# A change to a kernel

A Trainium2 kernel in Tile. Each change is traced through the code before it is run; then its result is given, and at the end why.

## The inputs

From the reference program:

~~~python
D_MODEL = 2048
BATCH = 1
SEQ = 256
DEPTH = 2
N_MIXERS = 2
N_SSD_LAYERS = (DEPTH + 1) // 2
N_DSA_LAYERS = DEPTH // 2
DN_ALPHA = (2.0 * DEPTH) ** 0.25
DN_BETA = (8.0 * DEPTH) ** -0.25
LN_EPS = 1e-5
RMS_EPS = 1e-6
SSD_EXPAND = 2
SSD_D_INNER = SSD_EXPAND * D_MODEL
SSD_HEAD_DIM = 64
SSD_N_HEADS = SSD_D_INNER // SSD_HEAD_DIM
SSD_N_GROUPS = 8
SSD_HEADS_PER_GROUP = SSD_N_HEADS // SSD_N_GROUPS
SSD_D_STATE = 128
SSD_D_CONV = 4
SSD_CHUNK = 256
SSD_CONV_DIM = SSD_D_INNER + 2 * SSD_N_GROUPS * SSD_D_STATE
SSD_IN_DIM = SSD_D_INNER + SSD_CONV_DIM + SSD_N_HEADS
SSD_NORM_GROUP = SSD_D_INNER // SSD_N_GROUPS
DSA_N_HEADS = 32
DSA_HEAD_DIM = 128
DSA_WIDTH = DSA_N_HEADS * DSA_HEAD_DIM
DSA_Q_RANK = 512
DSA_KV_RANK = 256
IDX_N_HEADS = 16
IDX_HEAD_DIM = 64
IDX_TOPK = 256
Q_BLOCK = 128
DSA_IN_DIM = DSA_Q_RANK + DSA_KV_RANK + IDX_HEAD_DIM + IDX_N_HEADS + DSA_WIDTH
kernel_name = 'hybrid_ssd_dsa_deepnorm'
~~~

The reference program's inputs, by name, type and shape:

~~~text
x: float32 [1, 256, 2048]
ssd_w_in: float32 [1, 2048, 10304]
ssd_conv_w: float32 [1, 4, 6144]
ssd_conv_b: float32 [1, 6144]
ssd_dt_bias: float32 [1, 64]
ssd_a_log: float32 [1, 64]
ssd_d_skip: float32 [1, 64]
ssd_norm_g: float32 [1, 4096]
ssd_w_out: float32 [1, 4096, 2048]
dsa_w_in: float32 [1, 2048, 4944]
dsa_q_norm_g: float32 [1, 512]
dsa_kv_norm_g: float32 [1, 256]
dsa_w_uq: float32 [1, 512, 4096]
dsa_w_uk: float32 [1, 32, 256, 128]
dsa_w_uv: float32 [1, 32, 256, 128]
dsa_w_idx_q: float32 [1, 512, 1024]
dsa_w_out: float32 [1, 4096, 2048]
ln_g: float32 [2, 2048]
ln_b: float32 [2, 2048]
~~~

## The kernel

This version passes the check below. Parts that the changes do not touch are left out, as marked.

~~~python
import math
from contextlib import ExitStack
import concourse.bass as bass
import concourse.tile as tile
from concourse import mybir
from concourse.masks import make_identity
from concourse._compat import with_exitstack
F32 = mybir.dt.float32
F32R = mybir.dt.float32r
I32 = mybir.dt.int32
AF = mybir.ActivationFunctionType
ALU = mybir.AluOpType
PSUM = bass.MemoryType.PSUM
P = 128
T = 256
D = 2048
KT = D // P
NG = 8
NH1 = 64
NH2 = 32
NIX = 16
ALPHA = 4.0 ** 0.25
LN_EPS = 1e-5
RMS_EPS = 1e-6
ATT_SCALE = 128.0 ** -0.5
BIG = 1.5e38
GONE = -3.4e38
MAGIC = 1597463007.0
# ... lines 29 to 32 left out
PC_CONV = 0
PC_NORM = 240
PC_SKIP = 272
PC_LNG = 304
PC_LNB = 320
PC_QG = 336
PC_KVG = 340
PC_N = 342
RAW = 3
SPLIT = 4
EARLY = 4
class Unit:
    def __init__(self, src, width, pe):
        self.src, self.width, self.pe = src, width, pe
class Stream:
    def __init__(self, nc, wraw, whi, wlo):
        self.nc, self.wraw, self.whi, self.wlo = nc, wraw, whi, wlo
        self.units, self.starts, self.active = [], {}, []
        self.raws, self.parts = {}, {}
        self.pos = self.ready = 0
        self.limit = 1 << 30
    def add(self, src, width, pe):
        self.units.append(Unit(src, width, pe))
        return len(self.units) - 1
    def side(self, i, gen):
        self.starts.setdefault(i, []).append(gen)
    def load(self, i):
        if i < len(self.units):
            u = self.units[i]
            r = self.wraw.tile([P, 1024], F32, tag="raw", name=f"raw{i}")
            self.nc.sync.dma_start(r[:, :u.width], u.src)
            self.raws[i] = r
    def convert(self, i, eng):
        if i < len(self.units):
            w = self.units[i].width
            r = self.raws.pop(i)
            h = self.whi.tile([P, 1024], F32R, tag="hi", name=f"hi{i}")
            l = self.wlo.tile([P, 1024], F32R, tag="lo", name=f"lo{i}")
            self.nc.scalar.activation(h[:, :w], r[:, :w], AF.Copy)
            eng.tensor_sub(l[:, :w], r[:, :w], h[:, :w].bitcast(F32))
            self.parts[i] = (h, l)
        self.load(i + RAW)
    def convert_to(self, end, eng=None):
        while self.ready < min(end, self.limit):
            self.convert(self.ready, eng or self.nc.vector)
            self.ready += 1
    def run(self, end):
        while self.pos < end:
            i = self.pos
            self.convert_to(i + SPLIT)
            self.units[i].pe(*self.parts.pop(i))
            self.active += [fn(*a) for fn, *a in self.starts.pop(i, [])]
            self.active = [g for g in self.active if next(g, self) is not self]
            self.pos += 1
    def drain(self):
        for g in self.active:
            for _ in g:
                pass
        self.active = []
@with_exitstack
def trunk_kernel(ctx: ExitStack, tc: tile.TileContext, x, xt, w1, wdt, dtp, prm, wo1,
# ... lines 94 to 96 left out
    cpool = ctx.enter_context(tc.tile_pool(name="cpool", bufs=1))
    big = ctx.enter_context(tc.tile_pool(name="big", bufs=1))
    wraw = ctx.enter_context(tc.tile_pool(name="wraw", bufs=RAW))
    whi = ctx.enter_context(tc.tile_pool(name="whi", bufs=SPLIT))
    wlo = ctx.enter_context(tc.tile_pool(name="wlo", bufs=SPLIT))
    dram = ctx.enter_context(tc.tile_pool(name="dram", bufs=1, space=bass.MemoryType.DRAM))
    p_acc = ctx.enter_context(tc.tile_pool(name="p_acc", bufs=3, space=PSUM))
    p_y = ctx.enter_context(tc.tile_pool(name="p_y", bufs=2, space=PSUM))
    p_m = ctx.enter_context(tc.tile_pool(name="p_m", bufs=2, space=PSUM))
    p_s = ctx.enter_context(tc.tile_pool(name="p_s", bufs=1, space=PSUM))
    st = Stream(nc, wraw, whi, wlo)
    v = nc.vector
    def acc_tile(name):
        return p_acc.tile([P, 512], F32, tag="acc", name=name)
    def y_tile(name):
        return p_y.tile([P, 512], F32, tag="y", name=name)
    def m_tile(name):
        return p_m.tile([P, 512], F32, tag="m", name=name)
    def s_tile(name):
        return p_s.tile([P, 512], F32, tag="s", name=name)
    xT = big.tile([P, KT, 2 * T], F32R, tag="A", name="xT")
    scr = big.tile([P, 8192], F32, tag="C", name="scr")
    xr = scr[:, 0:4096].rearrange("p (k t) -> p k t", k=KT)
    w_dt = scr[:, 4096:5120].rearrange("p (k c) -> p k c", k=KT)
    par = cpool.tile([P, PC_N], F32, tag="par", name="par")
    dtb = cpool.tile([NH1, 2], F32, tag="dtb", name="dtb")
    nc.sync.dma_start(xr[:, 0:2, :], xt[:, 0:2, :])
    nc.gpsimd.dma_start(w_dt, wdt)
    nc.sync.dma_start(xr[:, 2:6, :], xt[:, 2:6, :])
    nc.gpsimd.dma_start(xr[:, 6:11, :], xt[:, 6:11, :])
    nc.sync.dma_start(xr[:, 11:16, :], xt[:, 11:16, :])
    nc.gpsimd.dma_start(dtb, dtp)
    nc.gpsimd.dma_start(par, prm)
    ident = cpool.tile([P, P], F32, tag="ident", name="ident")
    make_identity(nc, ident)
    cmask = cpool.tile([P, 384], F32, tag="cmask", name="cmask")
    nc.gpsimd.memset(cmask, 1.0)
    for a, w in ((0, 256), (256, 128)):
        nc.gpsimd.affine_select(out=cmask[:, a:a + w], in_=cmask[:, a:a + w], pattern=[[1, w]],
                                compare_op=ALU.is_ge, fill=0.0, base=0, channel_multiplier=-1)
    sel = cpool.tile([P, 2, 64], F32, tag="sel", name="sel")
    nc.gpsimd.memset(sel, 0.0)
    rowsel = cpool.tile([P, 2, P], F32, tag="rowsel", name="rowsel")
    nc.gpsimd.memset(rowsel, 1.0)
    rstdz = [cpool.tile([P, T], F32, tag=f"rstdz{k}", name=f"rstdz{k}") for k in range(2)]
    for k in range(2):
        nc.gpsimd.memset(sel[:, k, k:k + 1], 1.0 / 512.0)
        nc.gpsimd.affine_select(out=rowsel[:, k, :], in_=rowsel[:, k, :], pattern=[[0, P]],
                                compare_op=ALU.is_equal, fill=0.0, base=-k, channel_multiplier=1)
        nc.gpsimd.memset(rstdz[k], 0.0)
    convh = cpool.tile([P, 240], F32, tag="convh", name="convh")
    yg = [big.tile([P, KT, 2 * T], F32R, tag="B", name="yg0"), None]
    def rsqrt(pool, dst, val, n, w, tag):
        t = pool.tile([n, w], F32, tag=tag, name=tag)
        v.tensor_scalar(t.bitcast(I32), val.bitcast(I32), 1, None, op0=ALU.logical_shift_right)
        v.tensor_scalar(dst.bitcast(I32), t.bitcast(I32), -1, MAGIC, op0=ALU.mult, op1=ALU.add)
        for k in range(3):
            v.tensor_mul(t, dst, dst)
            v.scalar_tensor_tensor(t, t, -0.5, val, op0=ALU.mult, op1=ALU.mult)
            v.scalar_tensor_tensor(dst, t, 1.5, dst, op0=ALU.add, op1=ALU.mult)
            yield
    def rsqrt1(dst, val, t):
        v.tensor_scalar(t.bitcast(I32), val.bitcast(I32), 1, None, op0=ALU.logical_shift_right)
        v.tensor_scalar(dst.bitcast(I32), t.bitcast(I32), -1, MAGIC1, op0=ALU.mult, op1=ALU.add)
        for a in (A0, A1, A2):
            v.tensor_scalar(t, dst, dst, val, op0=ALU.mult, op1=ALU.mult)
            v.scalar_tensor_tensor(dst, t, -3.0 * a * a, dst, op0=ALU.add, op1=ALU.mult)
    def now(gen):
        for _ in gen:
            pass
    ssd = ExitStack()
    sp1 = ssd.enter_context(tc.tile_pool(name="sp1", bufs=1))
    sp2 = ssd.enter_context(tc.tile_pool(name="sp2", bufs=2))
    sp3 = ssd.enter_context(tc.tile_pool(name="sp3", bufs=3))
    acs_d = dram.tile([NH1, T], F32, tag="acs_d", name="acs_d")
    dtk = sp1.tile([P, 2, NH1], F32, tag="dtk", name="dtk")
    ask = sp1.tile([P, 2, NH1], F32, tag="ask", name="ask")
    p_dt = y_tile("p_dt")
    def small(k, n=T):
        return scr[0:NH1, 5120 + T * k:5120 + T * k + n]
    def dt_steps():
        x0, e, s, z, q, dtT, acs = (small(k) for k in range(7))
        an = small(7, 1)
        nc.scalar.activation(x0, p_dt[0:NH1, 0:T], AF.Identity, bias=dtb[:, 0:1])
        nc.scalar.activation(an, dtb[:, 1:2], AF.Exp)
        v.scalar_tensor_tensor(e, x0, -1.0, x0, op0=ALU.mult, op1=ALU.min)
        v.tensor_scalar_mul(an, an, -1.0)
        nc.scalar.activation(e, e, AF.Exp)
        v.tensor_scalar_add(s, e, 2.0)
        v.reciprocal(z, s)
# ... lines 187 to 191 left out
        for c in (15, 13, 11, 9, 7, 5, 3):
            v.scalar_tensor_tensor(q, q, 1.0 / c, z, op0=ALU.add, op1=ALU.mult)
            if c in (11, 5):
                yield
        yield
        v.scalar_tensor_tensor(q, q, 1.0, s, op0=ALU.add, op1=ALU.mult)
        v.tensor_scalar_max(x0, x0, 0.0)
        v.scalar_tensor_tensor(dtT, q, 2.0, x0, op0=ALU.mult, op1=ALU.add)
        v.tensor_scalar_mul(x0, dtT, an)
        v.tensor_tensor_scan(acs, x0, x0, 0.0, ALU.add, ALU.bypass)
        nc.gpsimd.dma_start(acs_d, acs)
        yield
        yield
        pt = m_tile("p_dtt")
        for k, src in enumerate((dtT, acs)):
            for h in range(2):
                o = k * 128 + h * 64
                nc.tensor.transpose(pt[:, o:o + 64], src[:, h * P:(h + 1) * P],
                                    ident[0:NH1, 0:NH1])
        yield
        v.tensor_copy(dtk.rearrange("p a b -> p (a b)"), pt[:, 0:128])
        v.tensor_copy(ask.rearrange("p a b -> p (a b)"), pt[:, 128:256])
        yield
        yg[1] = big.tile([P, KT, 2 * T], F32R, tag="C", name="yg1")
        yield
    def stream_w(half, cell, name):
        def pe(h, l):
            if half == 0:
                cell["ps"] = acc_tile(name)
            ps, src = cell["ps"][:, 0:T], cell["x"][0]
            for k in range(8):
                kt = half * 8 + k
                hk, lk = h[:, k * P:(k + 1) * P], l[:, k * P:(k + 1) * P]
                xh, xl = src[:, kt, 0:T], src[:, kt, T:2 * T]
                nc.tensor.matmul(ps, hk, xh, start=(kt == 0), stop=False)
                nc.tensor.matmul(ps, hk, xl, start=False, stop=False)
                nc.tensor.matmul(ps, lk, xh, start=False, stop=(kt == 15))
        return pe
    G = [dict() for _ in range(NG)]
    MS = {}
    def conv_steps(g, kind, ci, cc, cell):
        ps = cell["ps"]
        acc = sp3.tile([P, T], F32, tag="cacc", name=f"ca{cc}")
        rw = sp3.tile([P, T], F32, tag="craw", name=f"cr{cc}")
        def w(k):
            return convh[:, cc * 5 + k:cc * 5 + k + 1]
        nc.scalar.activation(acc, ps[:, 0:T], AF.Identity, scale=w(3), bias=w(4))
        nc.scalar.activation(rw, ps[:, 0:T], AF.Copy)
        yield
        for k in (2, 1, 0):
            d = 3 - k
            v.scalar_tensor_tensor(acc[:, d:], rw[:, :T - d], w(k), acc[:, d:],
                                   op0=ALU.mult, op1=ALU.add)
        yield
        nc.scalar.activation(rw, acc, AF.Tanh)
        yield
        if kind == "x":
            dst = sp2.tile([P, T], F32, tag="xs", name=f"xs{g}_{ci}", bufs=13)
        else:
            dst = sp1.tile([P, T], F32, tag=kind, name=f"{kind}{g}")
        v.scalar_tensor_tensor(dst, rw, 1.0, acc, op0=ALU.add, op1=ALU.mult)
        G[g][(kind, ci)] = dst
        yield
    def z_steps(g, ci, cell):
        ps = cell["ps"]
        th = sp3.tile([P, T], F32, tag="craw", name=f"zt{g}_{ci}")
        nc.scalar.activation(th, ps[:, 0:T], AF.Tanh, scale=0.5)
        yield
        zs = sp2.tile([P, T], F32, tag="zs", name=f"zs{g}_{ci}", bufs=4)
        v.scalar_tensor_tensor(zs, th, 1.0, ps[:, 0:T], op0=ALU.add, op1=ALU.mult)
        G[g][("z", ci)] = zs
        yield
    def cb_steps(g):
        pm = m_tile(f"cb{g}")
        b, c = G[g][("B", 0)], G[g][("C", 0)]
        nc.tensor.matmul(pm[:, 0:256], b[:, 0:P], c, start=True, stop=True)
        nc.tensor.matmul(pm[:, 256:384], b[:, P:T], c[:, P:T], start=True, stop=True)
        yield
        cm = sp2.tile([P, 384], F32, tag="cbm", name=f"cbm{g}")
        v.tensor_mul(cm, pm[:, 0:384], cmask)
        G[g]["cbm"] = cm
        yield
    def abc_steps(g, c):
        h = g * 8 + 2 * c
        a = sp3.tile([P, 2, T], F32, tag="abc", name=f"abc{h}")
        nc.gpsimd.dma_start(a, acs_d[h:h + 2, :].rearrange("(o h) t -> o h t", o=1)
                            .broadcast_to([P, 2, T]))
        G[g][("abc", c)] = a
        yield
    def m_steps(g, c):
        a = G[g].pop(("abc", c))
        es = []
        for k in range(2):
            hh = g * 8 + 2 * c + k
            e = sp3.tile([P, 384], F32, tag="E", name=f"E{hh}")
            v.tensor_scalar(e[:, 0:256], a[:, k, :], ask[:, 0, hh:hh + 1], 0.0,
                            op0=ALU.subtract, op1=ALU.min)
            v.tensor_scalar(e[:, 256:384], a[:, k, P:T], ask[:, 1, hh:hh + 1], 0.0,
                            op0=ALU.subtract, op1=ALU.min)
            es.append(e)
        yield
        for e in es:
            nc.scalar.activation(e, e, AF.Exp)
        yield
        ms = []
        for k, e in enumerate(es):
            hh = g * 8 + 2 * c + k
            m = sp2.tile([P, 384], F32, tag="M", name=f"M{hh}", bufs=4)
            cm = G[g]["cbm"]
            for s, a, b in ((0, 0, 256), (1, 256, 384)):
                v.scalar_tensor_tensor(m[:, a:b], e[:, a:b], dtk[:, s, hh:hh + 1], cm[:, a:b],
                                       op0=ALU.mult, op1=ALU.mult)
            ms.append(m)
        G[g][("M", c)] = ms
        yield
    def xst_steps(g, half):
        xsT = sp3.tile([P, 2, 2, P], F32, tag="xsT", name=f"xsT{g}_{half}")
        pm = m_tile(f"pxs{g}_{half}")
        for c in (0, 1):
            for s in (0, 1):
                o = (2 * c + s) * P
                nc.tensor.transpose(pm[:, o:o + P],
                                    G[g][("x", 2 * half + c)][:, s * P:(s + 1) * P], ident)
        yield
        nc.scalar.activation(xsT.rearrange("p c s k -> p (c s k)"), pm, AF.Copy)
        G[g][("xsT", half)] = xsT
        yield
    def y_steps(g, c):
        ms = G[g].pop(("M", c))
        py = y_tile(f"y{g}_{c}")
        xsT = G[g][("xsT", c // 2)]
        for s in (0, 1):
            ws = slice(s * 256, 256 + s * 128)
            for k in (0, 1):
                ks = slice(64 * k, 64 * k + 64)
                nc.tensor.matmul(py[ks, s * P:T], xsT[:, c % 2, s, ks], ms[k][:, ws],
                                 start=(s == 0), stop=(s == 1), skip_group_check=True)
        yield
        vt = G[g][("x", c)]
        j = PC_SKIP + g * 4 + c
        v.scalar_tensor_tensor(vt, vt, par[:, j:j + 1], py[:, 0:T], op0=ALU.mult, op1=ALU.add)
        v.tensor_mul(vt, vt, G[g].pop(("z", c)))
        yield
        sq = sp1.tile([P, T], F32, tag="sq", name=f"sq{g}_{c}")
        nc.scalar.activation(sq, vt, AF.Square)
        yield
        yield
        b, k = divmod(g, 2)
        if k == 0 and c == 0:
            MS[b] = s_tile(f"ms{b}")
        nc.tensor.matmul(MS[b][0:64, 0:T], sel[:, k, :], sq,
                         start=(k == 0 and c == 0), stop=(k == 1 and c == 3))
        yield
    def norm_steps(b):
        rs = rstdz[b % 2]
        ms = sp1.tile([2, T], F32, tag="msv", name=f"msv{b}")
        v.tensor_scalar_add(ms, MS[b][0:2, 0:T], 4.0 * RMS_EPS)
        yield from rsqrt(sp1, rs[0:2, :], ms, 2, T, "rq")
        yield
        yield
        pr = m_tile(f"rb{b}")
        for k in (0, 1):
            nc.tensor.matmul(pr[:, k * T:(k + 1) * T], rowsel[:, k, :], rs, start=True, stop=True)
        yield
        rb = sp1.tile([P, 512], F32, tag="rb", name=f"rbs{b}")
        nc.scalar.activation(rb, pr, AF.Copy)
        yield
        fts = {}
        for c in range(10):
            if c > 1:
                cc = 8 * b + c - 2
                dst = yg[cc // 16][:, cc % 16, :]
                v.tensor_sub(dst[:, T:2 * T], fts.pop(c - 2), dst[:, 0:T].bitcast(F32))
            if 0 < c < 9:
                cc = 8 * b + c - 1
                nc.scalar.activation(yg[cc // 16][:, cc % 16, 0:T], fts[c - 1], AF.Copy)
            if c < 8:
                g, cc = 2 * b + c // 4, 8 * b + c
                ft = fts[c] = sp3.tile([P, T], F32, tag="yf", name=f"yf{cc}")
                v.scalar_tensor_tensor(ft, G[g].pop(("x", c % 4)),
                                       par[:, PC_NORM + cc:PC_NORM + cc + 1],
                                       rb[:, (c // 4) * T:(c // 4 + 1) * T],
                                       op0=ALU.mult, op1=ALU.mult)
            yield
    xcell = [xT]
    for g in range(NG):
        for kind, n in (("B", 1), ("C", 1), ("x", 4), ("z", 4)):
            for ci in range(n):
                cell = {"x": xcell}
                for half in range(2):
                    k = len(st.units)
                    i = st.add(w1[k], 1024, stream_w(half, cell, f"acc{k}"))
                if kind == "z":
                    st.side(i, (z_steps, g, ci, cell))
                else:
                    cc = {"x": g * 4 + ci, "B": 32 + g, "C": 40 + g}[kind]
                    st.side(i, (conv_steps, g, kind, ci, cc, cell))
    n_ssd = len(st.units)
    def out_proj(arr, act, name, evac, lead, tail):
        cells = [{} for _ in range(4)]
        def mm(n, kb, h, l, half):
            ps = cells[n]["ps"][half]
            for k in range(2):
                kk = kb * 2 + k
                a = act[kk // 16][:, kk % 16, :]
                ah = a[:, half * P:(half + 1) * P]
                al = a[:, T + half * P:T + (half + 1) * P]
                hs, ls = h[:, k * 512:(k + 1) * 512], l[:, k * 512:(k + 1) * 512]
                nc.tensor.matmul(ps, ah, hs, start=(kk == 0), stop=False)
                nc.tensor.matmul(ps, ah, ls, start=False, stop=False)
                nc.tensor.matmul(ps, al, hs, start=False, stop=(kk == 31))
        held = []
        def unit(n, kb):
            def pe(h, l):
                if kb == 0:
                    mk = (acc_tile, y_tile)[n % 2]
                    cells[n]["ps"] = [mk(f"{name}{n}_{j}") for j in range(2)]
                mm(n, kb, h, l, 0)
                if n == 3 and kb >= 12:
                    held.append((n, kb, h, l))
                    if kb == 15:
                        tail(cells[n], held, mm)
                else:
                    mm(n, kb, h, l, 1)
            i = st.add(arr[n * 16 + kb], 1024, pe)
            if kb == 15 and n < 3:
                for half in range(2):
# ... lines 419 to 428 left out
    L = {}
    def residual(n, half, cell):
        cs = slice(n * 512, (n + 1) * 512)
        rr = L["r"][:, half, cs]
        v.scalar_tensor_tensor(rr, L["x"][:, half, cs], ALPHA, cell["ps"][half],
                               op0=ALU.mult, op1=ALU.add)
        v.bn_stats(L["st"][:, half, n, :], rr)
        yield
# ... lines 437 to 440 left out
    for g in range(NG):
        u = 20 * g
        gap = 5 if g < 7 else 2
        st.side(u + 9, (cb_steps, g))
        st.side(u + 13, (xst_steps, g, 0))
# ... lines 446 to 454 left out
    for a, b in ((0, 2), (2, 6), (6, 11), (11, 16)):
        nc.scalar.activation(xT[:, a:b, 0:T], xr[:, a:b, :], AF.Copy)
        v.tensor_sub(xT[:, a:b, T:2 * T], xr[:, a:b, :], xT[:, a:b, 0:T].bitcast(F32))
    for kt in range(KT):
        nc.tensor.matmul(p_dt[0:NH1, 0:T], w_dt[:, kt, :], xr[:, kt, :],
                         start=(kt == 0), stop=(kt == KT - 1))
    v.tensor_scalar_mul(convh, par[:, PC_CONV:PC_CONV + 240], 0.5)
    st.run(n_ssd + 27)
    ssd.close()
    d1 = ctx.enter_context(tc.tile_pool(name="d1", bufs=1))
    d2 = ctx.enter_context(tc.tile_pool(name="d2", bufs=2))
    rx = big.tile([P, 4, D], F32, tag="A", name="rx")
    L["r"], L["x"] = rx[:, 0:2, :], rx[:, 2:4, :]
    L["st"] = d1.tile([P, 2, 4, 6], F32, tag="st", name="st1")
    for n in range(2):
        cs = slice(n * 1024, (n + 1) * 1024)
        nc.gpsimd.dma_start(L["x"][:, :, cs], x[:, cs].rearrange("(h p) c -> p h c", p=P))
    x1_d = dram.tile([P, 2, D], F32, tag="x1_d", name="x1_d")
    def ln_stats(half):
        mv, rs, ve, t = (d1.tile([P, k], F32, tag=f"{t}{half}", name=f"{t}{half}")
                         for t, k in (("mv", 2), ("rs", 1), ("ve", 1), ("t", 1)))
        v.bn_aggr(mv, L["st"][:, half].rearrange("p a b -> p (a b)"))
        v.tensor_scalar_add(ve, mv[:, 1:2], LN_EPS)
        rsqrt1(rs, ve, t)
        return mv, rs
    X1 = []
    def stream_tok(kb, width, cell, name, held=None):
        def mm(kb, h, l, half):
            ps = cell["ps"][half][:, 0:width]
            for k in range(2):
                kt = kb * 2 + k
                ah = X1[0][:, kt, half * P:(half + 1) * P]
                al = X1[0][:, kt, T + half * P:T + (half + 1) * P]
                hs, ls = h[:, k * width:(k + 1) * width], l[:, k * width:(k + 1) * width]
                nc.tensor.matmul(ps, ah, hs, start=(kt == 0), stop=False)
                nc.tensor.matmul(ps, ah, ls, start=False, stop=False)
                nc.tensor.matmul(ps, al, hs, start=False, stop=(kt == 15))
        def pe(h, l):
            if kb == 0:
                cell["ps"] = [acc_tile(f"{name}{j}") for j in range(2)]
            mm(kb, h, l, 0)
            if held is None:
                mm(kb, h, l, 1)
                return
            held.append((kb, h, l))
            if len(held) == EARLY:
                L["second_half"](0)
                for a in held:
                    mm(*a, 1)
                L["second_half"](1)
        return pe
    GT = {}
    def gate_steps(h, cell):
        ps = cell["ps"]
        th = d2.tile([P, T], F32, tag="og", name=f"gth{h}", bufs=3)
        nc.scalar.activation(th, ps[:, 0:T], AF.Tanh, scale=0.5)
        yield
        g = d2.tile([P, T], F32, tag="gate", name=f"gate{h}", bufs=12)
        v.scalar_tensor_tensor(g, th, 1.0, ps[:, 0:T], op0=ALU.add, op1=ALU.mult)
        GT[h] = g
        yield
    def add_gate(h):
        cell = {"x": xcell}
        for half in range(2):
            i = st.add(wg[h * 2 + half], 1024, stream_w(half, cell, f"g{h}"))
        st.side(i, (gate_steps, h, cell))
    A = {}
    def lat_norm(cell, width, g0, nt, name, dst):
        bs = d1.tile([P, 2, 6], F32, tag=name + "b", name=name + "b")
        mv = d1.tile([P, 2, 2], F32, tag=name + "m", name=name + "m")
        ss = d1.tile([P, 2], F32, tag=name + "s", name=name + "s")
        rs = d1.tile([P, 2], F32, tag=name + "r", name=name + "r")
        ps, tok, dst = cell["ps"], A[name], A[dst]
        for half in range(2):
            nc.scalar.activation(tok[:, half, :], ps[half][:, 0:tok.shape[2]], AF.Copy)
            v.bn_stats(bs[:, half], ps[half][:, 0:width])
        yield
        for half in range(2):
            v.bn_aggr(mv[:, half, :], bs[:, half])
        v.tensor_mul(ss, mv[:, :, 0], mv[:, :, 0])
        v.scalar_tensor_tensor(ss, ss, RMS_EPS, mv[:, :, 1], op0=ALU.add, op1=ALU.add)
        now(rsqrt(d1, rs, ss, P, 2, "sq"))
        for half in range(2):
            v.tensor_scalar_mul(tok[:, half, 0:width], tok[:, half, 0:width], rs[:, half:half + 1])
        yield
        yield
        for q in range(nt // 2):
            pm = m_tile(f"{name}t{q}")
            for k in range(2):
                for half in range(2):
                    o = k * T + half * P
                    c = (2 * q + k) * P
                    nc.tensor.transpose(pm[:, o:o + P], tok[:, half, c:c + P], ident)
            yield
            for k in range(2):
                kt = 2 * q + k
                gs = par[:, g0 + kt:g0 + kt + 1]
                hi, lo = dst[:, kt, 0:T], dst[:, kt, T:2 * T]
                nc.scalar.activation(hi, pm[:, k * T:(k + 1) * T], AF.Copy, scale=gs)
                v.scalar_tensor_tensor(lo, pm[:, k * T:(k + 1) * T], gs, hi.bitcast(F32),
                                       op0=ALU.mult, op1=ALU.subtract)
            yield
    def kidx_steps(cell):
# ... lines 558 to 563 left out
        yield
        pm = m_tile("kdt")
        for half in range(2):
            nc.tensor.transpose(pm[:, half * P:(half + 1) * P], kd[:, half, :], ident)
        yield
        for k in range(2):
            ks = slice(64 * k, 64 * k + 64)
            v.tensor_copy(A["kp"][ks, k, :], pm[ks, 0:T])
        yield
    cells = {"kv": {}, "q": {}}
    held = []
    for kb in range(8):
        i = st.add(wcq[kb], 1024, stream_tok(kb, 512, cells["q"], "qp",
                                             held if kb < EARLY else None))
    st.side(i, (lat_norm, cells["q"], 512, PC_QG, 4, "q", "cqT"))
    for kb in range(8):
        i = st.add(wkv[kb], 672, stream_tok(kb, 336, cells["kv"], "kvp"))
    st.side(i, (lat_norm, cells["kv"], 256, PC_KVG, 2, "kv", "ckvT"))
    st.side(i, (kidx_steps, cells["kv"]))
    gates = iter(range(NH2))
    for _ in range(3):
        add_gate(next(gates))
    def idx_pe(q, cell):
        def pe(h, l):
            cell["ps"] = acc_tile(f"ix{q}")
            for k in range(2):
                ps = cell["ps"][:, k * T:(k + 1) * T]
                for kt in range(4):
                    o = (k * 4 + kt) * P
                    nc.tensor.matmul(ps, h[:, o:o + P], cqT[:, kt, 0:T], start=(kt == 0), stop=False)
                    nc.tensor.matmul(ps, h[:, o:o + P], cqT[:, kt, T:2 * T], start=False, stop=False)
                    nc.tensor.matmul(ps, l[:, o:o + P], cqT[:, kt, 0:T], start=False, stop=(kt == 3))
        return pe
    def idx_steps(q, cell):
        qx = A["qx"][:, q]
        nc.scalar.activation(qx.rearrange("p a b -> p (a b)"), cell["ps"], AF.Copy)
        yield
        yield
# ... lines 602 to 604 left out
        for k in range(2):
            c = 2 * q + k
            pa = y_tile(f"sa{c}")
            pb = m_tile(f"sb{c}")
            nc.tensor.matmul(pa, qx[:, k, P:T], kp.rearrange("p a b -> p (a b)"),
                             start=True, stop=True)
            nc.tensor.matmul(pb[:, 0:T], qx[:, k, 0:P], kp[:, :, 0:P], start=True, stop=True)
            ra, rb = A["ra"][:, k], A["rb"][:, k]
            yield
            nc.scalar.activation(ra, pa, AF.Relu)
            nc.scalar.activation(rb, pb[:, 0:T], AF.Relu)
            for j in range(2):
                hd = 2 * c + j
                v.scalar_tensor_tensor(sc[:, 128:384], ra[:, j * T:(j + 1) * T],
                                       wi[:, 1, hd:hd + 1], sc[:, 128:384],
                                       op0=ALU.mult, op1=ALU.add)
                v.scalar_tensor_tensor(sc[:, 0:128], rb[:, j * P:(j + 1) * P],
                                       wi[:, 0, hd:hd + 1], sc[:, 0:128],
                                       op0=ALU.mult, op1=ALU.add)
        yield
    def top_steps():
        sc = A["sc"]
        for k in range(8):
            for j, (a, b) in enumerate(((0, 128), (128, 384))):
                m8 = d2.tile([P, 8], F32, tag=f"m8{j}", name=f"m8_{k}_{j}")
                v.max(m8, sc[:, a:b])
                v.match_replace(sc[:, a:b], m8, sc[:, a:b], GONE)
            if k % 2:
                yield
        v.tensor_scalar(mb, sc, -3.2e38, -BIG, op0=ALU.is_gt, op1=ALU.mult)
        v.tensor_add(mb, mb, A["cb"])
        yield
    for q in range(4):
        cell = {}
        i = st.add(wix[q], 1024, idx_pe(q, cell))
        st.side(i, (idx_steps, q, cell))
    st.side(i + 5, (top_steps,))
    for _ in range(3):
        add_gate(next(gates))
    PR = {}
    def pair_a(p):
        def pe(h, l):
            pk, pv = acc_tile(f"k{p}"), acc_tile(f"v{p}")
            for k in range(2):
                ps = pk[:, k * T:(k + 1) * T]
                for ct in range(2):
                    o = ct * 256 + k * P
                    nc.tensor.matmul(ps, h[:, o:o + P], ckvT[:, ct, 0:T], start=(ct == 0), stop=False)
                    nc.tensor.matmul(ps, h[:, o:o + P], ckvT[:, ct, T:2 * T], start=False, stop=False)
                    nc.tensor.matmul(ps, l[:, o:o + P], ckvT[:, ct, 0:T], start=False, stop=(ct == 1))
            for s in range(2):
                ps = pv[:, s * T:(s + 1) * T]
                for ct in range(2):
                    o = 512 + ct * 256
                    ch = ckvT[:, ct, s * P:(s + 1) * P]
                    cl = ckvT[:, ct, T + s * P:T + (s + 1) * P]
                    nc.tensor.matmul(ps, ch, h[:, o:o + T], start=(ct == 0), stop=False)
                    nc.tensor.matmul(ps, ch, l[:, o:o + T], start=False, stop=False)
                    nc.tensor.matmul(ps, cl, h[:, o:o + T], start=False, stop=(ct == 1))
            PR[p] = {"pk": pk, "pv": pv}
        return pe
    def pair_b(p):
        def pe(h, l):
            pq = acc_tile(f"q{p}")
            for k in range(2):
                ps = pq[:, k * T:(k + 1) * T]
                for kt in range(4):
                    o = (k * 4 + kt) * P
                    nc.tensor.matmul(ps, h[:, o:o + P], cqT[:, kt, 0:T], start=(kt == 0), stop=False)
                    nc.tensor.matmul(ps, h[:, o:o + P], cqT[:, kt, T:2 * T], start=False, stop=False)
                    nc.tensor.matmul(ps, l[:, o:o + P], cqT[:, kt, 0:T], start=False, stop=(kt == 3))
            PR[p]["pq"] = pq
        return pe
    def evac_steps(p, names):
        for nm in names:
            t = d2.tile([P, 2, T], F32, tag="h" + nm, name=f"h{nm}{p}", bufs=3)
            nc.scalar.activation(t.rearrange("p a b -> p (a b)"), PR[p]["p" + nm], AF.Copy)
            PR[p][nm] = t
        yield
    def head_steps(h):
        p, k = divmod(h, 2)
        qT, kT, vv = PR[p]["q"][:, k, :], PR[p]["k"][:, k, :], PR[p]["v"]
        pl = y_tile(f"lg{h}")
        nc.tensor.matmul(pl[:, 0:128], qT[:, 0:P], kT[:, 0:P], start=True, stop=True)
        nc.tensor.matmul(pl[:, 128:384], qT[:, P:T], kT, start=True, stop=True)
        yield
        lg = d2.tile([P, 384], F32, tag="lg", name=f"lgs{h}")
        mx = d2.tile([P, 2], F32, tag="mx", name=f"mx{h}")
        sm = d2.tile([P, 2], F32, tag="sm", name=f"sm{h}")
        rn = d2.tile([P, 2], F32, tag="rn", name=f"rn{h}")
        parts = ((0, 0, 128), (1, 128, 384))
        for j, a, b in parts:
            v.tensor_tensor_reduce(out=lg[:, a:b], in0=pl[:, a:b], in1=mb[:, a:b],
                                   scale=-ATT_SCALE, scalar=3.0e38, op0=ALU.add, op1=ALU.min,
                                   accum_out=mx[:, j:j + 1])
        yield
        for j, a, b in parts:
            nc.scalar.activation(lg[:, a:b], lg[:, a:b], AF.Exp, scale=-1.0,
                                 bias=mx[:, j:j + 1], accum_out=sm[:, j:j + 1])
        yield
        v.reciprocal(rn, sm)
        for j, a, b in parts:
            v.tensor_scalar(lg[:, a:b], lg[:, a:b], rn[:, j:j + 1], 0.5,
                            op0=ALU.mult, op1=ALU.mult)
        yield
        yield
        pt = m_tile(f"pt{h}")
        for a in (0, 128, 256):
            nc.tensor.transpose(pt[:, a:a + 128], lg[:, a:a + 128], ident)
        yield
        prT = d2.tile([P, 384], F32, tag="prT", name=f"prT{h}")
        nc.scalar.activation(prT, pt[:, 0:384], AF.Copy)
        yield
        yield
        po = y_tile(f"o{h}")
        nc.tensor.matmul(po[:, 0:T], vv[:, 0, k * P:(k + 1) * P], prT[:, 0:256],
                         start=True, stop=False)
        nc.tensor.matmul(po[:, P:T], vv[:, 1, k * P:(k + 1) * P], prT[:, 256:384],
                         start=False, stop=True)
        yield
        og = d2.tile([P, T], F32, tag="og", name=f"og{h}", bufs=3)
        v.tensor_mul(og, po[:, 0:T], GT.pop(h))
        if h == 0:
            OG.append(big.tile([P, KT, 2 * T], F32R, tag="A", name="og0"))
        if h == 16:
            OG.append(big.tile([P, KT, 2 * T], F32R, tag="C", name="og1"))
        dst = OG[h // 16][:, h % 16, :]
        yield
        nc.scalar.activation(dst[:, 0:T], og, AF.Copy)
# ... lines 734 to 736 left out
    OG = []
    left = NH2 - 6
    for p in range(NH2 // 2):
        src = wab[2 * p]
# ... lines 741 to 747 left out
        for _ in range(n):
            add_gate(next(gates))
    n_heads = len(st.units)
    def residual2(n, half, cell):
        cs = slice(n * 512, (n + 1) * 512)
        rr = L["r"][:, half, cs]
        v.scalar_tensor_tensor(rr, rr, ALPHA, cell["ps"][half], op0=ALU.mult, op1=ALU.add)
        v.bn_stats(L["st"][:, half, n, :], rr)
        yield
    out_proj(wo2, OG, "o2_", residual2, 13, lambda *a: L["tail2"](*a))
    pts = {}
    def normed(half):
        mv, rs = ln_stats(half)
        for n in range(4):
            s = L["r"][:, half, n * 512:(n + 1) * 512]
            v.tensor_scalar(s, s, mv[:, 0:1], rs, op0=ALU.subtract, op1=ALU.mult)
    def turn(half, q):
        pts[half, q] = pm = (m_tile, m_tile, s_tile, y_tile)[q](f"x1t{half}{q}")
        for j in range(4):
            kt = 4 * q + j
            nc.tensor.transpose(pm[:, j * P:(j + 1) * P], L["r"][:, half, kt * P:(kt + 1) * P],
                                ident)
    def put(half, q):
        t = d2.tile([P, 4, P], F32, tag="hv", name=f"x1f{half}{q}", bufs=3)
        for j in range(4):
            kt = 4 * q + j
            gs, bs = (par[:, c + kt:c + kt + 1] for c in (PC_LNG, PC_LNB))
            nc.scalar.activation(t[:, j, :], pts[half, q][:, j * P:(j + 1) * P], AF.Identity,
                                 scale=gs, bias=bs)
        hi, lo = (X1[0][:, 4 * q:4 * q + 4, o + half * P:o + (half + 1) * P] for o in (0, T))
        v.tensor_copy(hi, t)
        v.tensor_sub(lo, t, hi.bitcast(F32))
    def tail1(cell, held, mm):
        now(residual(3, 0, cell))
        normed(0)
        X1.append(big.tile([P, KT, 2 * T], F32R, tag="B", name="x1T"))
# ... lines 784 to 802 left out
    def second_half(k):
        if k == 0:
            for q in range(4):
                turn(1, q)
        for q in range(2 * k, 2 * k + 2):
            put(1, q)
        st.limit = 1 << 30
# ... lines 810 to 812 left out
    sC = big.tile([P, 8192], F32, tag="C", name="sC")
    o = [0]
    def area(*shape):
        n = math.prod(shape)
        t = sC[:, o[0]:o[0] + n]
        o[0] += n
        if len(shape) == 2:
            t = t.rearrange("p (a b) -> p a b", a=shape[0])
        elif len(shape) == 3:
            t = t.rearrange("p (a b c) -> p a b c", a=shape[0], b=shape[1])
        return t
# ... lines 824 to 826 left out
    ckvT = d1.tile([P, 2, 2 * T], F32R, tag="ckvT", name="ckvT")
    cqT = d1.tile([P, 4, 2 * T], F32R, tag="cqT", name="cqT")
    A.update(ckvT=ckvT, cqT=cqT)
    mb = d1.tile([P, 384], F32, tag="mb", name="mb")
# ... lines 831 to 833 left out
        nc.gpsimd.affine_select(out=A["cb"][:, a:a + w], in_=A["cb"][:, a:a + w],
                                pattern=[[-1, w]], compare_op=ALU.is_ge, fill=-BIG, base=b,
                                channel_multiplier=1)
    nc.gpsimd.tensor_copy(A["sc"], A["cb"])
    st.run(n_o1 + EARLY)
    for n in range(4):
        cs = slice(n * 512, (n + 1) * 512)
        gb = [d2.tile([P, 512], F32, tag=t, name=f"gb{n}_{t}", bufs=3) for t in ("hk", "hq")]
        for k in range(2):
            nc.gpsimd.dma_start(gb[k], lnr[k:k + 1, cs].broadcast_to([P, 512]))
        for half in range(2):
# ... lines 845 to 848 left out
    def last(cell, held, mm):
        def stats(half):
            now(residual2(3, half, cell))
            mv, rs = ln_stats(half)
            nm = d1.tile([P, 1], F32, tag=f"nm{half}", name=f"nm{half}")
            v.scalar_tensor_tensor(nm, mv[:, 0:1], -1.0, rs, op0=ALU.mult, op1=ALU.mult)
            return mv, rs, nm
        def finish(half, n, on_v, mv, rs, nm):
            cs = slice(n * 512, (n + 1) * 512)
            s = L["r"][:, half, cs]
            if on_v:
                v.scalar_tensor_tensor(s, s, mv[:, 0:1], gbf[:, 0, cs],
                                       op0=ALU.subtract, op1=ALU.mult)
                v.scalar_tensor_tensor(s, s, rs, gbf[:, 1, cs], op0=ALU.mult, op1=ALU.add)
            else:
                nc.scalar.activation(s, s, AF.Identity, scale=rs, bias=nm)
                nc.gpsimd.tensor_mul(s, s, gbf[:, 0, cs])
                nc.gpsimd.tensor_add(s, s, gbf[:, 1, cs])
            nc.sync.dma_start(out[half * P:(half + 1) * P, cs], s)
# ... lines 868 to 880 left out
    fin = big.tile([P, 4, D], F32, tag="B", name="fin")
# ... lines 882 to 888 left out
    def blocks(w, cols):
        k, n = w.shape
        w = w.reshape(k // 256, 2, P, n // cols, cols).transpose(3, 0, 2, 1, 4)
        return w.reshape(-1, P, 2 * cols)
    def columns(w):
        n = w.shape[1]
        return w.reshape(2, 8, P, n // P, P).transpose(3, 0, 2, 1, 4).reshape(-1, P, 1024)
    def chan(a):
        a = a.reshape((-1, P) + a.shape[1:])
        return np.swapaxes(a, 0, 1).reshape(P, -1)
# ... lines 899 to 911 left out
    def pairs(w, nk):
        return w.reshape(nk, P, 16, 256).transpose(2, 1, 0, 3)
# ... lines 914 to 933 left out
def kernel(**inputs):
# ... lines 935 to 941 left out
    for name, a in _arrays({k: _np.asarray(a) for k, a in inputs.items()}).items():
        a = _np.ascontiguousarray(a)
        arrays[f"in_{name}_dram"] = a
        args.append(nc.dram_tensor(f"in_{name}_dram", a.shape, _mybir.dt.from_np(a.dtype), kind="ExternalInput").ap())
    args.append(nc.dram_tensor("out_0_dram", (T, D), _mybir.dt.float32, kind="ExternalOutput").ap())
# ... lines 947 to 951 left out
~~~

## The check

Each version is built for the chip and then run in the instruction-level simulator with its race detector on. The run must end, and the outputs must be finite and agree with the reference within bounds. A version can fail by a data race, a semaphore race, a deadlock, NaN or inf, wrong values, a read of memory that it has not written, or a refusal by the build. The simulator fills memory that was never written with NaN and refuses most reads of bytes that still belong to an earlier tile. Tile gives a tile its slot at its first write; tiles of one tag take their slots in the order in which the code first writes them, while other ready work may be reordered; a deadlock over slots is found when the kernel is built. The race detector takes semaphore waits and drains, with what follows from them, as order. Queue order serves between TensorE's matmuls and transposes, except in the row-tile case below; on another engine it does not order a compute instruction's write after an earlier compute instruction's read, whatever the distance. It also counts as data races, when nothing orders them, two engines on one PSUM bank and 32-partition quadrant, reads included; two matmuls from different row tiles of one tiling mode into one bank and quadrant; and two Pool instructions in which different Q7 cores both read or both write the same 16 partitions, the cores being counted from each operand's start partition. A wait on an engine's compute instruction covers its earlier compute instructions. Most reads of SBUF or PSUM bytes last written under another tensor's name are refused, padding included.

## Change 1, to the kernel above

~~~diff
--- before.py
+++ after.py
@@ -170,7 +170,7 @@
     sp3 = ssd.enter_context(tc.tile_pool(name="sp3", bufs=3))
     acs_d = dram.tile([NH1, T], F32, tag="acs_d", name="acs_d")
     dtk = sp1.tile([P, 2, NH1], F32, tag="dtk", name="dtk")
-    ask = sp1.tile([P, 2, NH1], F32, tag="ask", name="ask")
+    nas = sp1.tile([P, 2, NH1], F32, tag="nas", name="nas")
     p_dt = y_tile("p_dt")
     def small(k, n=T):
         return scr[0:NH1, 5120 + T * k:5120 + T * k + n]
@@ -210,23 +210,27 @@
                                     ident[0:NH1, 0:NH1])
         yield
         v.tensor_copy(dtk.rearrange("p a b -> p (a b)"), pt[:, 0:128])
-        v.tensor_copy(ask.rearrange("p a b -> p (a b)"), pt[:, 128:256])
+        v.tensor_scalar_mul(nas.rearrange("p a b -> p (a b)"), pt[:, 128:256], -1.0)
         yield
         yg[1] = big.tile([P, KT, 2 * T], F32R, tag="C", name="yg1")
         yield
+    def mm3(ps, hk, lk, both, first, last):
+        nc.tensor.matmul(ps, hk, both, start=first, stop=False, skip_group_check=True)
+        nc.tensor.matmul(ps[:, 0:T], lk, both[:, 0:T], start=False, stop=last,
+                         skip_group_check=True)
     def stream_w(half, cell, name):
         def pe(h, l):
             if half == 0:
                 cell["ps"] = acc_tile(name)
-            ps, src = cell["ps"][:, 0:T], cell["x"][0]
             for k in range(8):
-                kt = half * 8 + k
-                hk, lk = h[:, k * P:(k + 1) * P], l[:, k * P:(k + 1) * P]
-                xh, xl = src[:, kt, 0:T], src[:, kt, T:2 * T]
-                nc.tensor.matmul(ps, hk, xh, start=(kt == 0), stop=False)
-                nc.tensor.matmul(ps, hk, xl, start=False, stop=False)
-                nc.tensor.matmul(ps, lk, xh, start=False, stop=(kt == 15))
+                kt, ks = half * 8 + k, slice(k * P, (k + 1) * P)
+                mm3(cell["ps"], h[:, ks], l[:, ks], cell["x"][0][:, kt, :], kt == 0, kt == 15)
         return pe
+    def halves(dst, ps):
+        nc.scalar.activation(dst, ps[:, T:2 * T], AF.Copy)
+        yield
+        v.tensor_add(dst, ps[:, 0:T], dst)
+        yield
     G = [dict() for _ in range(NG)]
     MS = {}
     def conv_steps(g, kind, ci, cc, cell):
@@ -235,8 +239,8 @@
         rw = sp3.tile([P, T], F32, tag="craw", name=f"cr{cc}")
         def w(k):
             return convh[:, cc * 5 + k:cc * 5 + k + 1]
-        nc.scalar.activation(acc, ps[:, 0:T], AF.Identity, scale=w(3), bias=w(4))
-        nc.scalar.activation(rw, ps[:, 0:T], AF.Copy)
+        yield from halves(rw, ps)
+        nc.scalar.activation(acc, rw, AF.Identity, scale=w(3), bias=w(4))
         yield
         for k in (2, 1, 0):
             d = 3 - k
@@ -254,11 +258,12 @@
         yield
     def z_steps(g, ci, cell):
         ps = cell["ps"]
+        zs = sp2.tile([P, T], F32, tag="zs", name=f"zs{g}_{ci}", bufs=4)
+        yield from halves(zs, ps)
         th = sp3.tile([P, T], F32, tag="craw", name=f"zt{g}_{ci}")
-        nc.scalar.activation(th, ps[:, 0:T], AF.Tanh, scale=0.5)
-        yield
-        zs = sp2.tile([P, T], F32, tag="zs", name=f"zs{g}_{ci}", bufs=4)
-        v.scalar_tensor_tensor(zs, th, 1.0, ps[:, 0:T], op0=ALU.add, op1=ALU.mult)
+        nc.scalar.activation(th, zs, AF.Tanh, scale=0.5)
+        yield
+        v.scalar_tensor_tensor(zs, th, 1.0, zs, op0=ALU.add, op1=ALU.mult)
         G[g][("z", ci)] = zs
         yield
     def cb_steps(g):
@@ -284,23 +289,15 @@
         for k in range(2):
             hh = g * 8 + 2 * c + k
             e = sp3.tile([P, 384], F32, tag="E", name=f"E{hh}")
-            v.tensor_scalar(e[:, 0:256], a[:, k, :], ask[:, 0, hh:hh + 1], 0.0,
-                            op0=ALU.subtract, op1=ALU.min)
-            v.tensor_scalar(e[:, 256:384], a[:, k, P:T], ask[:, 1, hh:hh + 1], 0.0,
-                            op0=ALU.subtract, op1=ALU.min)
+            nc.scalar.activation(e[:, 0:256], a[:, k, :], AF.Exp, bias=nas[:, 0, hh:hh + 1])
+            nc.scalar.activation(e[:, 256:384], a[:, k, P:T], AF.Exp, bias=nas[:, 1, hh:hh + 1])
             es.append(e)
-        yield
-        for e in es:
-            nc.scalar.activation(e, e, AF.Exp)
         yield
         ms = []
         for k, e in enumerate(es):
             hh = g * 8 + 2 * c + k
             m = sp2.tile([P, 384], F32, tag="M", name=f"M{hh}", bufs=4)
-            cm = G[g]["cbm"]
-            for s, a, b in ((0, 0, 256), (1, 256, 384)):
-                v.scalar_tensor_tensor(m[:, a:b], e[:, a:b], dtk[:, s, hh:hh + 1], cm[:, a:b],
-                                       op0=ALU.mult, op1=ALU.mult)
+            v.scalar_tensor_tensor(m, e, 1.0, G[g]["cbm"], op0=ALU.min, op1=ALU.mult)
             ms.append(m)
         G[g][("M", c)] = ms
         yield
@@ -309,11 +306,14 @@
         pm = m_tile(f"pxs{g}_{half}")
         for c in (0, 1):
             for s in (0, 1):
-                o = (2 * c + s) * P
+                o = (2 * s + c) * P
                 nc.tensor.transpose(pm[:, o:o + P],
                                     G[g][("x", 2 * half + c)][:, s * P:(s + 1) * P], ident)
         yield
-        nc.scalar.activation(xsT.rearrange("p c s k -> p (c s k)"), pm, AF.Copy)
+        h0 = g * 8 + 4 * half
+        v.tensor_mul(xsT.rearrange("p s c (k q) -> p s (c k) q", k=2),
+                     pm.rearrange("p (s h q) -> p s h q", s=2, h=4),
+                     dtk[:, :, h0:h0 + 4].unsqueeze(3).broadcast_to([P, 2, 4, 64]))
         G[g][("xsT", half)] = xsT
         yield
     def y_steps(g, c):
@@ -324,7 +324,7 @@
             ws = slice(s * 256, 256 + s * 128)
             for k in (0, 1):
                 ks = slice(64 * k, 64 * k + 64)
-                nc.tensor.matmul(py[ks, s * P:T], xsT[:, c % 2, s, ks], ms[k][:, ws],
+                nc.tensor.matmul(py[ks, s * P:T], xsT[:, s, c % 2, ks], ms[k][:, ws],
                                  start=(s == 0), stop=(s == 1), skip_group_check=True)
         yield
         vt = G[g][("x", c)]
@@ -506,11 +506,12 @@
     GT = {}
     def gate_steps(h, cell):
         ps = cell["ps"]
+        g = d2.tile([P, T], F32, tag="gate", name=f"gate{h}", bufs=12)
+        yield from halves(g, ps)
         th = d2.tile([P, T], F32, tag="og", name=f"gth{h}", bufs=3)
-        nc.scalar.activation(th, ps[:, 0:T], AF.Tanh, scale=0.5)
-        yield
-        g = d2.tile([P, T], F32, tag="gate", name=f"gate{h}", bufs=12)
-        v.scalar_tensor_tensor(g, th, 1.0, ps[:, 0:T], op0=ALU.add, op1=ALU.mult)
+        nc.scalar.activation(th, g, AF.Tanh, scale=0.5)
+        yield
+        v.scalar_tensor_tensor(g, th, 1.0, g, op0=ALU.add, op1=ALU.mult)
         GT[h] = g
         yield
     def add_gate(h):
~~~

### Trace

1. Hunks in order.
- `ask` becomes `nas`: sp1, same shape, holding the negated cumulative sum.
- `mm3` is new. `stream_w` now writes all 512 columns of an acc bank.
- `halves` is new: one ACT copy and one DVE add.
- `conv_steps` and `z_steps` go through `halves`. Tags craw, cacc and zs are affected.
- `m_steps` takes Exp with a bias on ACT, then one DVE `min`/`mult` against cbm.
- `xst_steps` changes the order to (s, c) and multiplies by `dtk`. `y_steps` follows the index order.
- `gate_steps` goes through `halves`. Tags gate and og are affected.

2. Does `mm3` compute the same sum? At kt=0, `matmul(ps, hk, both, start=first...)` covers columns 0:512 of one 2 KiB bank. The Trainium skill's PSUM page says that `first_mm` clears the bank's bits, then overwrites and sets the bits it writes. The next matmul, `ps[:, 0:T], lk, both[:, 0:T]` with start False, therefore adds onto set bits. At kt=1 to 15 both matmuls add. At the end, columns 0:256 hold hk·xh + lk·xh and columns 256:512 hold hk·xl. The old three terms are split over two halves, and `halves` sums them.

3. Sizes: `both` is `[:, kt, :]` of a `[P, KT, 2*T]` F32R tile, contiguous, so the moving operand has 512 columns, which is the limit. Both parts of xT are written, `xT[:, a:b, 0:T]` and `xT[:, a:b, T:2 * T]`, before `st.run`. Does the upper half lack a stop? Only the 0:T matmul carries `stop=last`. `last_mm` has no effect on the chip, and both calls set `skip_group_check=True`.

4. `halves` operands: ACT reads PSUM and writes SBUF. DVE then takes one PSUM input and one SBUF input, and writes SBUF. Both are legal. The two reads of the bank are on different engines, but the add also reads `dst`, which the copy writes. That dependency orders the two reads.

5. A conv's acc bank lives one segment longer. With the side at unit 1, the copy follows pe(1) and the add follows pe(2). New acc tiles start at pe(2) and pe(4), and a fourth tile would start at pe(6). Three slots suffice.

6. Do the longer conv stages overrun their tags? Segments are now copy, add, acc, taps, tanh, dst, at +0 to +5 (formerly ending at +3). craw lives +0 to +5. The convs start at 1, 3, 5, 7, so rw lives over 1–6, 3–8, 5–10, 7–12. At unit 5 three are live, and the first is released at 6 before the fourth starts at 7. Later, x3's rw covers 11–16, z0's th is first written at 15, and z3's th covers 21–22. The next group's B rw starts at 21. No more than three are live. cacc lives +2 to +5, which is at most two or three tiles.

7. Are results set before their consumers in Python order? B's dst is at 1+5=6 and C's at 8; `st.side(u + 9, (cb_steps, g))` comes after both. x0 is ready at 10 and x1 at 12; `st.side(u + 13, (xst_steps, g, 0))` comes after both. x2 is ready at 14 and x3 at 16, z0 at 16 and z3 at 22. The starts of xst half 1, `m_steps` and `y_steps` are on left-out lines 446 to 454, so no fault is drawn from them.

8. zs is written one unit earlier, z0 at u+13. Four slots mean that the next group's z0 at u+33 and z3 at u+39 need the matching `G[g].pop(("z", c))` product issued earlier. The y starts are not printed. Running to `n_ssd + 27` must still fit the roughly 17 norm segments after y(7,3), which suggests that y starts early enough.

9. z arithmetic: zs holds the full sum, th = tanh(0.5·zs), and the final zs = (th+1)·zs. In conv, rw is the full sum, acc = w3·rw + b, and the taps then read rw. Tanh overwrites rw after the taps, a write after reads that Tile orders. The values match.

10. `m_steps`: old, exp(min(a − ask, 0)); new, `AF.Exp, bias=nas` and then `e` min 1.0. Since min(exp(u),1) = exp(min(u,0)), the two agree. All 384 columns of e are written, as 0:256 and 256:384. `nas` is a [P,1] slice, legal as an ACT bias.

11. Can exp overflow? For t < s the difference a_t − a_s is positive and sums up to 127 steps of dt·|A|. Above about 88 it gives inf in fp32. `op0=ALU.min` with 1.0 turns inf into 1.0 before the multiply, and `cmask` has made cbm 0 there, so 0·1 = 0. No inf·0 forms. Whether the difference reaches 88 depends on the inputs' values, which are not printed. The check asks for finite outputs, and the inf would be confined to e.

12. `xst_steps` layout: the transpose goes to o=(2s+c)·128, so pm index = 256s+128c+64k+q. The view "p (s h q)" with h=4 has h=2c+k. The destination merges (c k), strides 128 and 64 with k of size 2, into a uniform stride of 64. The scale is `dtk[:, :, h0:h0 + 4]` with h0=8g+4·half, so the head is 8g+2(2·half+c)+k, equal to the old `hh`. The partition is the source time within block s, matching dtk's second index.

13. Operand legality: pm is the only PSUM input, dtk is in SBUF with a step of 0 on the last dim, and each has three free dims. `y_steps` reads `xsT[:, s, c % 2, ks]`, consistent with the new order. The skip term uses `G[g][("x", c)]`, which is not scaled by dt. The factor dt is thus applied once, having been removed from m.

14. Is dtk written before xst's product at u+14? In `dt_steps` the printed yields put the `tensor_copy` at about segment 6, plus whatever lines 187 to 191 add. Its start is left out; a start near unit 0 puts it well before 14. `nas` is written in the same segment as dtk, all 128 columns, from `pt[:, 128:256]`, which the transposes wrote.

15. Gates: g is first written one segment earlier, in 12 slots. th moves two segments later in og, with 3 slots. How many gates are added per pair is on left-out lines 741 to 747. Each gate's reader remains `GT.pop(h)`. The acc bank is released after the add without waiting for th.

16. Weighing: the algebra, layout, slot counts and PSUM bits close on printed lines. The riskiest new access is the unclamped Exp, closed by `op0=ALU.min` ahead of `op1=ALU.mult`. Next come the segment shifts against unprinted start units. The forecast is a pass, with some weight on an intermediate inf or a slot or ordering fault in the hidden schedule.

Verdict before the run: it passes the check (chance of passing: 75 in 100).

### Result

The version produced NaN or inf.

~~~text
NonfiniteError: dt.float32@abc6_827_set:[[512, 128], [1, 256]]_acted has 1 nonfinite elements, 0.0030517578125%
~~~

## Trying a fix

Step 11 raised this overflow and kept it inside `e`; the run refuses it there. `abc6` is the tile of heads 6 and 7. Its row step is 512, the 256-column pattern is `a[:, k, :]`, and 1 of 128·256 elements is 0.0030517578125%. The message does not tell which k. `AF.Exp` with `bias=nas` takes exp(a_t − a_s) before any clamp. Above the diagonal the difference is positive, largest at t = 0, s = 127, so one element past about 88 gives inf, and `op0=ALU.min` comes an instruction too late. The 256:384 call has the same slip. The exponent must be capped at zero before Exp. Relu of a_s − a_t, then Exp with scale −1, does that on ACT, and leaves the single DVE product in place.

~~~diff
--- before.py
+++ after.py
@@ -171,5 +171,5 @@
     acs_d = dram.tile([NH1, T], F32, tag="acs_d", name="acs_d")
     dtk = sp1.tile([P, 2, NH1], F32, tag="dtk", name="dtk")
-    nas = sp1.tile([P, 2, NH1], F32, tag="nas", name="nas")
+    ask = sp1.tile([P, 2, NH1], F32, tag="ask", name="ask")
     p_dt = y_tile("p_dt")
     def small(k, n=T):
@@ -211,5 +211,5 @@
         yield
         v.tensor_copy(dtk.rearrange("p a b -> p (a b)"), pt[:, 0:128])
-        v.tensor_scalar_mul(nas.rearrange("p a b -> p (a b)"), pt[:, 128:256], -1.0)
+        v.tensor_copy(ask.rearrange("p a b -> p (a b)"), pt[:, 128:256])
         yield
         yg[1] = big.tile([P, KT, 2 * T], F32R, tag="C", name="yg1")
@@ -290,7 +290,12 @@
             hh = g * 8 + 2 * c + k
             e = sp3.tile([P, 384], F32, tag="E", name=f"E{hh}")
-            nc.scalar.activation(e[:, 0:256], a[:, k, :], AF.Exp, bias=nas[:, 0, hh:hh + 1])
-            nc.scalar.activation(e[:, 256:384], a[:, k, P:T], AF.Exp, bias=nas[:, 1, hh:hh + 1])
+            nc.scalar.activation(e[:, 0:256], a[:, k, :], AF.Relu, scale=-1.0,
+                                 bias=ask[:, 0, hh:hh + 1])
+            nc.scalar.activation(e[:, 256:384], a[:, k, P:T], AF.Relu, scale=-1.0,
+                                 bias=ask[:, 1, hh:hh + 1])
             es.append(e)
+        yield
+        for e in es:
+            nc.scalar.activation(e, e, AF.Exp, scale=-1.0)
         yield
         ms = []
~~~

Relu gives max(a_s − a_t, 0), finite and never negative, so Exp of its negative lies between 0 and 1; causal entries keep exp(a_t − a_s). All 384 columns are written before Exp reads them. The extra yield returns `M` to its segment in the kernel before the change, and no tile or slot is added. What remains is a fault later in the run, in the split sums or the scaled `xsT`, hidden so far by the early stop; their algebra closes, so a pass is likely. Chance of passing: 87 in 100.

The patched version passed the check.

The run confirms the cure for the check: with the exponent capped before Exp, the kernel runs to the end with finite, agreeing outputs. It was not run on a chip. The patch gives up the merged subtraction and Exp, and `nas` with it, and brings back a separate Exp pass. No run tested the added `yield` alone. `op0=ALU.min` with 1.0 is now redundant, and the product with `cbm` could be a plain multiply.

## Why change 1 failed

The rule is the check's own: a version fails by NaN or inf, and the simulator applied that to the output of one activation, not just to the kernel's outputs. Every element that Exp computes counts, including those that `cmask` later removes. Before the change, `op0=ALU.subtract, op1=ALU.min` against 0.0 ran ahead of Exp and kept its argument at or below zero.

By the code's arithmetic, +inf becomes 1.0 and meets the mask's 0, so the result on a chip would be unharmed. That is not run.

On a chip. Only the checker objects to this; by the code and the pages no harm to the result on a chip follows (not run).

The trace in hindsight. Step 11 went wrong. It found the unclamped difference and the bound near 88, then closed with "The check asks for finite outputs, and the inf would be confined to e". The check lists NaN or inf as a failure of its own, beside wrong values, and the run showed it applied to an intermediate result, so confinement to `e` closed nothing.

Step 16 repeated the error: "closed by `op0=ALU.min` ahead of `op1=ALU.mult`" protects `m`, not the Exp result written one instruction earlier. Its forecast did leave "some weight on an intermediate inf".

Step 11 also left the size of the difference to the inputs' values. The magnitudes are not printed, so certainty was out of reach, but the removed `ALU.subtract`, `ALU.min` pair was the only bound on that argument.

The algebra in steps 10 and 12 and the craw count in step 6 hold on recount, and the patched version, which keeps the split sums and the scaled `xsT`, agrees with the reference.

To carry over. When a clamp moves from before an Exp to after it, bound the Exp's argument over every element computed, masked ones included. A later `min` or mask does not excuse an intermediate inf under a check that inspects each result.
